# Four Strassen-Winograd column groups in each 14-tile FFN pass, with revised tensor-engine waits around the shared pair bank

A Trainium2 kernel in raw Bass, reviewed for correctness before it was run.

## The reference

~~~python
import math
import jax, jax.numpy as jnp
from jax import lax
import numpy as np
D_MODEL = 2048
BATCH = 1
SEQ = 256
DEPTH = 2
N_A = DEPTH // 2
N_B = DEPTH - N_A
POOL_WINDOWS = (2, 4, 8, 16)
N_POOL_GROUPS = len(POOL_WINDOWS)
POOL_GROUP = D_MODEL // N_POOL_GROUPS
N_HEADS = 16
QK_NOPE_DIM = 128
QK_ROPE_DIM = 64
QK_DIM = QK_NOPE_DIM + QK_ROPE_DIM
V_DIM = 128
Q_LORA_RANK = 512
KV_LORA_RANK = 512
ROPE_BASE = 10000.0
ATTN_SCALE = 1.0 / math.sqrt(QK_DIM)
Q_BLOCK = 128
FFN_MULT = 256
D_FF = ((8 * D_MODEL + 3 * FFN_MULT - 1) // (3 * FFN_MULT)) * FFN_MULT
NORM_EPS = 1e-6
POS_OFFSET_MAX = 4096
kernel_name = "yoco_pool_mla_hybrid"
def rms_norm(x, g):
    xf = x.astype(jnp.float32)
    y = xf * lax.rsqrt(jnp.mean(xf * xf, axis=-1, keepdims=True) + NORM_EPS)
    return (y * g.astype(jnp.float32)).astype(x.dtype)
def swiglu(h, w_gate, w_up, w_down):
    return (jax.nn.silu(h @ w_gate) * (h @ w_up)) @ w_down
def rope_tables(positions):
    half = QK_ROPE_DIM // 2
    inv_freq = ROPE_BASE ** (-jnp.arange(half, dtype=jnp.float32) / half)
    ang = positions.astype(jnp.float32)[..., None] * inv_freq
    return jnp.cos(ang), jnp.sin(ang)
def apply_rope(x, cos, sin):
    half = QK_ROPE_DIM // 2
    xf = x.astype(jnp.float32)
    x1, x2 = xf[..., :half], xf[..., half:]
    out = jnp.concatenate([x1 * cos - x2 * sin, x2 * cos + x1 * sin], axis=-1)
    return out.astype(x.dtype)
def multiscale_pool_mixer(h, pool_w, pool_scale):
    S = h.shape[1]
    hf = h.astype(jnp.float32)
    cs = jnp.cumsum(hf, axis=1)
    t = jnp.arange(S)
    outs = []
    for g, w in enumerate(POOL_WINDOWS):
        sl = slice(g * POOL_GROUP, (g + 1) * POOL_GROUP)
        c = cs[..., sl]
        c_prev = jnp.pad(c, ((0, 0), (w, 0), (0, 0)))[:, :S]
        count = jnp.minimum(t + 1, w).astype(jnp.float32)[None, :, None]
        diff = (c - c_prev) / count - hf[..., sl]
        outs.append(jnp.einsum('bsc,cd->bsd', diff.astype(h.dtype), pool_w[g]))
    return jnp.concatenate(outs, axis=-1) * pool_scale
def shared_mla_kv(h, w_kv_a, kv_latent_norm, w_kv_b, cos, sin):
    B, S, _ = h.shape
    kv = h @ w_kv_a
    c_kv = rms_norm(kv[..., :KV_LORA_RANK], kv_latent_norm)
    k_pe = apply_rope(kv[..., KV_LORA_RANK:], cos, sin)
    kv_up = (c_kv @ w_kv_b).reshape(B, S, N_HEADS, QK_NOPE_DIM + V_DIM)
    return kv_up[..., :QK_NOPE_DIM], k_pe, kv_up[..., QK_NOPE_DIM:]
def causal_mla_attention(q_nope, q_pe, k_nope, k_pe, v):
    S = q_nope.shape[1]
    outs = []
    for i in range(S // Q_BLOCK):
        s0, e = i * Q_BLOCK, (i + 1) * Q_BLOCK
        sc = (jnp.einsum('bqhd,bkhd->bhqk', q_nope[:, s0:e], k_nope[:, :e])
              + jnp.einsum('bqhr,bkr->bhqk', q_pe[:, s0:e], k_pe[:, :e]))
        sc = sc.astype(jnp.float32) * ATTN_SCALE
        mask = jnp.arange(e)[None, :] <= (s0 + jnp.arange(Q_BLOCK))[:, None]
        sc = jnp.where(mask, sc, -jnp.inf)
        p = jax.nn.softmax(sc, axis=-1).astype(v.dtype)
        outs.append(jnp.einsum('bhqk,bkhd->bqhd', p, v[:, :e]))
    return jnp.concatenate(outs, axis=1)
def mla_layer_mixer(h, w_q_a, q_latent_norm, w_q_b, w_o, k_nope, k_pe, v, cos, sin):
    B, S, _ = h.shape
    q = (rms_norm(h @ w_q_a, q_latent_norm) @ w_q_b).reshape(B, S, N_HEADS, QK_DIM)
    q_nope = q[..., :QK_NOPE_DIM]
    q_pe = apply_rope(q[..., QK_NOPE_DIM:], cos[:, :, None, :], sin[:, :, None, :])
    o = causal_mla_attention(q_nope, q_pe, k_nope, k_pe, v)
    return o.reshape(B, S, N_HEADS * V_DIM) @ w_o
def setup_inputs(seed: int = 0) -> dict:
    key = jax.random.key(seed)
    ks = jax.random.split(key, 24)
    f32 = jnp.float32
    def dense(k, shape, fan_in):
        return jax.random.normal(k, shape, f32) * (fan_in ** -0.5)
    def gain(k, shape):
        return 1.0 + 0.05 * jax.random.normal(k, shape, f32)
    x = jax.random.normal(ks[0], (BATCH, SEQ, D_MODEL), f32)
    positions = (jax.random.randint(ks[1], (BATCH, 1), 0, POS_OFFSET_MAX, dtype=jnp.int32)
                 + jnp.arange(SEQ, dtype=jnp.int32)[None, :])
    return {
        "x": x,
        "positions": positions,
        "pool_norm": gain(ks[2], (N_A, D_MODEL)),
        "pool_w": dense(ks[3], (N_A, N_POOL_GROUPS, POOL_GROUP, POOL_GROUP), POOL_GROUP),
        "pool_scale": gain(ks[4], (N_A, D_MODEL)),
        "kv_in_norm": gain(ks[5], (D_MODEL,)),
        "w_kv_a": dense(ks[6], (D_MODEL, KV_LORA_RANK + QK_ROPE_DIM), D_MODEL),
        "kv_latent_norm": gain(ks[7], (KV_LORA_RANK,)),
        "w_kv_b": dense(ks[8], (KV_LORA_RANK, N_HEADS * (QK_NOPE_DIM + V_DIM)), KV_LORA_RANK),
        "attn_norm": gain(ks[9], (N_B, D_MODEL)),
        "w_q_a": dense(ks[10], (N_B, D_MODEL, Q_LORA_RANK), D_MODEL),
        "q_latent_norm": gain(ks[11], (N_B, Q_LORA_RANK)),
        "w_q_b": dense(ks[12], (N_B, Q_LORA_RANK, N_HEADS * QK_DIM), Q_LORA_RANK),
        "w_o": dense(ks[13], (N_B, N_HEADS * V_DIM, D_MODEL), N_HEADS * V_DIM),
        "ffn_norm": gain(ks[14], (DEPTH, D_MODEL)),
        "w_gate": dense(ks[15], (DEPTH, D_MODEL, D_FF), D_MODEL),
        "w_up": dense(ks[16], (DEPTH, D_MODEL, D_FF), D_MODEL),
        "w_down": dense(ks[17], (DEPTH, D_FF, D_MODEL), D_FF),
        "final_norm": gain(ks[18], (D_MODEL,)),
    }
def reference(x, positions, pool_norm, pool_w, pool_scale, kv_in_norm, w_kv_a,
              kv_latent_norm, w_kv_b, attn_norm, w_q_a, q_latent_norm, w_q_b, w_o,
              ffn_norm, w_gate, w_up, w_down, final_norm):
    cos, sin = rope_tables(positions)
    k_nope = k_pe = v = None
    for l in range(DEPTH):
        if l == N_A:
            k_nope, k_pe, v = shared_mla_kv(rms_norm(x, kv_in_norm), w_kv_a,
                                            kv_latent_norm, w_kv_b, cos, sin)
        if l < N_A:
            x = x + multiscale_pool_mixer(rms_norm(x, pool_norm[l]), pool_w[l], pool_scale[l])
        else:
            b = l - N_A
            x = x + mla_layer_mixer(rms_norm(x, attn_norm[b]), w_q_a[b], q_latent_norm[b],
                                    w_q_b[b], w_o[b], k_nope, k_pe, v, cos, sin)
        x = x + swiglu(rms_norm(x, ffn_norm[l]), w_gate[l], w_up[l], w_down[l])
    return rms_norm(x, final_norm)
_drawn_inputs = setup_inputs
def setup_inputs(seed=0):
    import zlib
    import numpy as np
    out = dict(_drawn_inputs(seed))
    spreads = {}
    factors = {'kv_in_norm': 5.579, 'kv_latent_norm': 5.946, 'attn_norm': 8.0, 'q_latent_norm': 8.0}
    for name, (base, spread) in spreads.items():
        noise = np.random.default_rng([zlib.crc32(name.encode()), seed]).standard_normal(out[name].shape)
        drawn = base * np.exp(spread * noise) if base else spread * noise
        out[name] = __import__('jax').numpy.asarray(drawn.astype(out[name].dtype))
    for name, factor in factors.items():
        out[name] = (out[name] * factor).astype(out[name].dtype)
    return out
~~~

## The kernel before

This version passed the check below.

Parts that the change does not touch are left out, as marked.

~~~python
from contextlib import ExitStack
import numpy as np
import concourse.bass as bass
from concourse import mybir
F32 = mybir.dt.float32
F32R = mybir.dt.float32r
I32 = mybir.dt.int32
ALU = mybir.AluOpType
ACT = mybir.ActivationFunctionType
P = 128
SEQ = 256
D_MODEL = 2048
D_FF = 5632
WINDOWS = (2, 4, 8, 16)
HEADS = 16
NOPE, ROPE, V_DIM = 128, 64, 128
LATENT = 512
ATTN_SCALE = 1.0 / float(np.sqrt(NOPE + ROPE))
EPS = 1e-6
DT = D_MODEL // P
LT = LATENT // P
GROUPS = len(WINDOWS)
GT = DT // GROUPS
PAD = max(WINDOWS)
HG = HEADS // 2
WARM_UP = 8
X_CUTS = (0, 1, 2, 4, 8, 12, 16)
PASSES = 6
LAYER_PASSES = PASSES // 2
PASS_TILES = (16, 14, 14, 16, 14, 14)
PASS_GROUPS = (2, 3, 3, 2, 3, 3)
PASS_LEAD = (24, 4, 4, 24, 4, 4)
PASS_TAIL = 7
MIX_STEPS = 18
FH = PASS_TILES[-1]
RING_SLOTS = 8
PLAIN_SLOTS = 3
SPLIT_SLOTS = 4
TILES = 8
KTS = DT // 4
WIDE = 2 * P
COLS = 4 * P
LAST = D_MODEL // COLS
LAST_DT = DT - COLS // P
KPC = 2
LAST_CHUNKS = FH // KPC
Y_CUTS = (0, D_MODEL // 8, D_MODEL * 3 // 8, D_MODEL * 5 // 8, D_MODEL * 13 // 16, D_MODEL)
V_PIECES, A_PIECES = (0, 1, 2), (3, 4)
BODY = RING_SLOTS
C_IDENT = 0
C_MASK = C_IDENT + P
C_FREQ = C_MASK + 2 * P
C_SIGN = C_FREQ + 1
C_COLS = C_SIGN + 1
SPILL = P + PAD
BAND_IN = SPILL + P
B_FIRST, B_SECOND, B_LOW, B_COLS = 0, SEQ, SEQ + P, SEQ + P + PAD
G_POOL, G_SCALE, G_KV, G_ATTN, G_FFN0, G_FFN1, G_FINAL, G_LKV, G_LQ, G_COLS = (
    0, DT, 2 * DT, 3 * DT, 4 * DT, 5 * DT, 6 * DT, 7 * DT, 7 * DT + LT, 7 * DT + 2 * LT)
PRODUCTS = ("P1", "P5", "P6", "P2", "P7", "P3", "P4")
QUARTERS = ("W11", "W12", "W22", "W21")
READS = {"P1": "W11", "P5": "W11", "P6": "W11", "P2": "W21", "P7": "W12", "P3": "W22", "P4": "W21"}
def up_order(q):
    groups = PASS_GROUPS[q]
    seven = [("S", g, r, c) for g in range(groups) for r in PRODUCTS for c in range(2)]
    plain = [("P", p, c) for p in range(PASS_TILES[q] - 2 * groups) for c in range(4)]
    lead, tail = PASS_LEAD[q], PASS_TAIL
    order, mixed, done = plain[:lead], plain[lead:len(plain) - tail], 0
    for k, s in enumerate(seven):
        order.append(s)
        upto = (k + 1) * len(mixed) // len(seven)
        order += mixed[done:upto]
        done = upto
    return order + plain[len(plain) - tail:]
UP_ORDER = [up_order(q) for q in range(PASSES)]
PLAIN_TILES = [t - 2 * g for t, g in zip(PASS_TILES, PASS_GROUPS)]
PLAIN_BEFORE = [sum(PLAIN_TILES[:q]) for q in range(PASSES + 1)]
GROUPS_BEFORE = [sum(PASS_GROUPS[:q]) for q in range(PASSES + 1)]
UPS = [f"up{q}" for q in range(PASSES)]
DOWNS = [f"down{q}" for q in range(PASSES)]
def chunk_plan():
    chunks, tiles, c, t = {}, {}, 0, 0
    ffn = [((f"up{q}", len(UP_ORDER[q]), 2 * PLAIN_TILES[q]), (f"down{q}", 2 * DT, DT)) for q in range(PASSES)]
    first, second = sum(ffn[:LAYER_PASSES], ()), sum(ffn[LAYER_PASSES:], ())
    for name, nc_, nt in (
        ("pool", 2 * GROUPS, DT),
        *first,
        ("qa", 2 * LT, LT), ("kva", 2 * LT, LT), ("kpe", 2, 2),
        ("heads", 4 * HG, 8 * HG), ("wo", 2 * DT, DT),
        *second[:-1], (DOWNS[-1], 2 * LAST_DT, LAST_DT), ("last", LAST_CHUNKS, 2),
    ):
        chunks[name], tiles[name] = c, t
        c, t = c + nc_, t + nt
    chunks["end"] = c
    return chunks, tiles
CHUNK, TILE = chunk_plan()
def up_pass(n):
    for q in range(PASSES):
        if CHUNK[UPS[q]] <= n < CHUNK[DOWNS[q]]:
            return q
    return None
def up_step(n):
    q = up_pass(n)
    return None if q is None else UP_ORDER[q][n - CHUNK[UPS[q]]]
PLAIN_AT = [CHUNK[UPS[q]] + k for q in range(PASSES) for k, s in enumerate(UP_ORDER[q]) if s[0] == "P"]
PLAIN_NO = {n: k for k, n in enumerate(PLAIN_AT)}
GROUP_AT = {(GROUPS_BEFORE[q] + s[1], s[2], s[3]): CHUNK[UPS[q]] + k
            for q in range(PASSES) for k, s in enumerate(UP_ORDER[q]) if s[0] == "S"}
def raw_slot(n):
    s = up_step(n)
    if s is None:
        return n % RING_SLOTS
    if s[0] == "P":
        return RING_SLOTS + PLAIN_NO[n] % PLAIN_SLOTS
    return quarter_slot(READS[s[2]], s[3])
def quarter_slot(w, c):
    return 2 * QUARTERS.index(w) + c
def freed_by(g, w, c):
    return GROUP_AT[g, {"W11": "P2", "W12": "P7", "W22": "P3", "W21": "P4"}[w], c]
def wanted_by(g, w, c):
    return GROUP_AT[g, {"W11": "P1", "W12": "P1", "W22": "P5", "W21": "P2"}[w], c]
def up_loads(q):
    loads = []
    for k, s in enumerate(UP_ORDER[q]):
        n = CHUNK[UPS[q]] + k
        if s[0] == "P":
            before = PLAIN_NO[n] - PLAIN_SLOTS
            free = PLAIN_AT[before] if before >= 0 else 0
            loads.append((max(free, CHUNK[UPS[q]] - 1), n, ("chunk", n)))
    for g in range(GROUPS_BEFORE[q], GROUPS_BEFORE[q + 1]):
        for w in QUARTERS:
            for c in range(2):
                free = freed_by(g - 1, w, c) + (3 if w == "W11" else 0) if g > GROUPS_BEFORE[q] else 0
                if free == 0 and q % LAYER_PASSES == 0 and w in ("W22", "W21"):
                    free = CHUNK[UPS[q]] + MIX_STEPS + SPLIT_SLOTS
                loads.append((max(free, wanted_by(g, w, c) - 14, CHUNK[UPS[q]] - 1), wanted_by(g, w, c),
                              ("quarter", g, w, c)))
    return [load for _, _, load in sorted(loads, key=lambda x: x[:2])]
UP_LOADS = [up_loads(q) for q in range(PASSES)]
def load_numbers():
    numbers, count, order = {}, [0] * (RING_SLOTS + PLAIN_SLOTS), []
    for n in range(CHUNK["end"]):
        q = up_pass(n)
        if q is None:
            order.append(("chunk", n))
        elif n == CHUNK[UPS[q]]:
            order += UP_LOADS[q]
    for load in order:
        s = raw_slot(load[1]) if load[0] == "chunk" else quarter_slot(*load[2:])
        count[s] += 1
        numbers[load] = count[s]
    return numbers
LOAD_NO = load_numbers()
SQUARED = (DT, DT, LT, LT - 2, DT)
def squares_before(k):
    return sum(SQUARED[:k - 1])
def chunk_elems(n):
    for q, ph in enumerate(DOWNS):
        if CHUNK[ph] <= n < CHUNK[ph] + 2 * (LAST_DT if q == PASSES - 1 else DT):
            return PASS_TILES[q] // 2 * P
    if CHUNK["heads"] <= n < CHUNK["wo"] and (n - CHUNK["heads"]) % 4 == 0:
        return TILES * P // 2
    return TILES * P
def made(n):
    return n + 1 - CHUNK["up0"]
def plus(n, i, per):
    return n if i is None else i * per + n
def trunk(nc, xT, positions, consts, bands, gains, pool_first, pool_w, w_kv_a, w_k_pe, w_q_a, w_kv_k, w_kv_v, w_q_nope, w_q_pe,
          w_o, w_plain, w_group, w_down_first, w_down_rest, w_last, final_gain, out):
    with ExitStack() as ctx:
        def sem(name):
            return ctx.enter_context(nc.semaphore(name))
        def sb(name, shape, dt=F32):
            return ctx.enter_context(nc.sbuf_tensor(name, shape, dt))
        x = sb("x", [P, DT, SEQ])
        raw = sb("raw", [P, RING_SLOTS + PLAIN_SLOTS, TILES * P])
# ... lines 177 to 194 left out
        KB = 1024
# ... lines 196 to 241 left out
        END_CUTS = (0, COLS // 2, COLS)
        END_BANKS = (7, TILE[DOWNS[-1]] % 4)
        def last_bank(q, s):
            return 4 + 2 * (q % 2) + s
        ps = ctx.enter_context(nc.psum_tensor("ps", [P, 8, 512], F32))
        SCORES, HEADS_OUT, STATS = 4, 6, 7
        PAIR = 6
        MIXES = ("P5", "P6", "P7", "P3")
# ... lines 250 to 265 left out
        row_rstd_ready = sem("row_rstd_ready")
        part_copied = sem("part_copied")
        part_summed = sem("part_summed")
        part_gated = sem("part_gated")
        part_product = sem("part_product")
# ... lines 271 to 344 left out
        KV, Q = 0, 1
        INIT = 3
# ... lines 347 to 362 left out
        def _(sp):
            def load(n, src, i=None):
                s = n % RING_SLOTS
                before = n - RING_SLOTS
                if before >= 0 and up_pass(before) is not None:
# ... lines 368 to 372 left out
                    else:
                        sp.wait_ge(lo_ready, made(freed_by(g, w, c)))
                elif before >= 0:
                    sp.wait_ge(lo_ready, plus(made(before), i, BODY))
                sp.dma_start(raw[:, s, 0:chunk_elems(n)], src).then_inc(landed[s], 16)
# ... lines 378 to 451 left out
                    for c, w in enumerate((w_q_pe, w_q_nope, w_kv_k, w_kv_v)):
                        load(CHUNK["heads"] + 4 * g + c, w[plus(g, i, 2)], i)
            with sp.Fori(0, DT // 4) as i:
                for c in range(BODY):
                    load(CHUNK["wo"] + c, w_o[plus(2 * (c % 4) + c // 4, i, BODY)], i)
            for q in range(LAYER_PASSES, PASSES):
                ffn(q)
            for c in range(LAST_CHUNKS):
                load(CHUNK["last"] + c, w_last[c])
            for half in range(2):
                for done, k in ((y_done_v, 0), (y_done_a, 3), (y_done_v, 1), (y_done_a, 4), (y_done_v, 2)):
                    pieces = A_PIECES if k in A_PIECES else V_PIECES
                    sp.wait_ge(done, len(pieces) * half + pieces.index(k) + 1)
                    cols = slice(Y_CUTS[k], Y_CUTS[k + 1])
                    sp.dma_start(out[half, :, cols], y[:, half, cols]).then_inc(stored, 16)
            sp.wait_ge(stored, 2 * len(V_PIECES + A_PIECES) * 16)
        @block.tensor
        def _(pe):
            def product3(n, j, bank, moving, start, stop):
                s = n % SPLIT_SLOTS
                pe.matmul(ps[:, bank, :], w_hi[:, s, j * P:(j + 1) * P], moving, start=start, stop=False)
                return pe.matmul(ps[:, bank, 0:SEQ], w_lo[:, s, j * P:(j + 1) * P], moving[:, 0:SEQ],
                                 start=False, stop=stop)
            def product_one(n, j, bank, moving, start, stop):
                s = n % SPLIT_SLOTS
                dst = ps[:, bank, 0:SEQ]
                pe.matmul(dst, w_hi[:, s, j * P:(j + 1) * P], moving[:, 0:SEQ], start=start, stop=False)
                pe.matmul(dst, w_hi[:, s, j * P:(j + 1) * P], moving[:, SEQ:], start=False, stop=False)
                return pe.matmul(dst, w_lo[:, s, j * P:(j + 1) * P], moving[:, 0:SEQ], start=False, stop=stop)
            def bank_free(t, i=None, per=0):
                if t >= 4:
                    pe.wait_ge(evacuated, plus(t - 3, i, per))
            def long_tile(n, t, operand, kts, i=None, per=0, each=None, product=product3):
                for c in range(2):
                    pe.wait_ge(lo_ready, plus(made(n + c), i, BODY))
                    if c == 0:
                        bank_free(t, i, per)
                    for j in range(kts):
                        kt = c * kts + j
                        if each is not None:
                            each(kt)
                        mm = product(n + c, j, t % 4, operand[:, kt, :], kt == 0, kt == 2 * kts - 1)
                    mm.then_inc(chunks_used, 1)
            def first_tiles(n, t, xg_before, chunks=range(4)):
                for c in chunks:
                    half, m = c // 2, c % 2
                    pe.wait_ge(lo_ready, made(n + c))
                    if half == 0:
                        if t == TILE["up0"]:
                            pe.wait_ge(evacuated, GT + m + 1)
                        else:
                            bank_free(t + m)
                    for j in range(TILES):
                        kt = half * TILES + j
                        if m == 0:
                            pe.wait_ge(xg_ready, xg_before + kt + 1)
                        mm = product3(n + c, j, (t + m) % 4, xg[:, kt, :], kt == 0, kt == DT - 1)
                    mm.then_inc(chunks_used, 1)
            def sum_over_partitions(k, by_rows=False):
                pe.wait_ge(squares_added, squares_before(k + 1))
                pe.wait_ge(root_ready, k)
                mm = pe.matmul(ps[:, STATS, 0:SEQ], ones[:, :], square_sum[:, :], start=True, stop=not by_rows)
                if by_rows:
                    for s in range(2):
                        mm = pe.matmul(ps[:, STATS, SEQ + 2 * s:SEQ + 2 * s + 2], square_sum[:, s * P:(s + 1) * P],
                                       ones[:, 0:2], start=False, stop=(s == 1))
                mm.then_inc(stats_summed, 1)
            pe.wait_ge(ones_ready, 1)
            for _ in range(WARM_UP):
                pe.matmul(ps[:, SCORES, 0:P], ones[:, :], ones[:, :], start=True, stop=True)
            def pool_product(g, half):
                c = 2 * g + half
                for j in range(2):
                    kt = 2 * half + j
                    pe.wait_ge(w_part[c] if c < 2 and j == 0 else landed[c], 16)
                    pe.wait_ge(pool_gained, GT * g + kt + 1)
                    for s in range(2):
                        if kt == 0 and g == 3:
                            pe.wait_ge(z_ready, 2 * (g - 2) + s + 1)
                        mm = pe.matmul(ps[:, product_bank(g, s), :], x_pool[:, GT * g + kt, s * P:(s + 1) * P],
                                       raw[:, c, j * GT * P:(j + 1) * GT * P], start=(kt == 0), stop=(kt == GT - 1))
                mm.then_inc(chunks_used, 1)
            def token_squares():
                pe.wait_ge(quarter_ready, 4)
                for s in range(2):
                    mm = pe.matmul(ps[:, s, 0:2], x_square[:, DT - GT, s * P:(s + 1) * P], ones[:, 0:2],
                                   start=True, stop=True)
                mm.then_inc(stats_summed, 1)
            def mix(g):
                pe.wait_ge(z_ready, 2 * g + 2)
                for j in range(GT):
                    t = GT * g + j
                    if t >= 4 and t not in (12, 13):
                        pe.wait_ge(evacuated, t - 3)
                    bank = mix_bank(t)
                    first_hi, first_lo = (z[:, g % 2, 0, part, j * P:(j + 1) * P] for part in range(2))
                    second_hi, second_lo = (z[:, g % 2, 1, part, j * P:(j + 1) * P] for part in range(2))
                    pe.matmul(ps[:, bank, 0:SEQ], first_hi, band[:, g, B_FIRST:B_FIRST + SEQ], start=True, stop=False)
                    pe.matmul(ps[:, bank, 0:SPILL], first_lo, band[:, g, B_FIRST:B_FIRST + SPILL], start=False,
                              stop=False)
                    pe.matmul(ps[:, bank, 0:PAD], first_hi, band[:, g, B_LOW:B_LOW + PAD], start=False, stop=False)
                    pe.matmul(ps[:, bank, P:SEQ], second_hi, band[:, g, B_SECOND:B_SECOND + P], start=False,
                              stop=False)
                    pe.matmul(ps[:, bank, P:SEQ], second_lo, band[:, g, B_SECOND:B_SECOND + P], start=False,
                              stop=True).then_inc(mixed, 1)
            pool_product(0, 0)
            pool_product(0, 1)
            pool_product(1, 0)
            pool_product(1, 1)
            pool_product(2, 0)
            token_squares()
            pool_product(2, 1)
            pe.wait_ge(band_ready, 3)
            mix(0)
            pool_product(3, 0)
            pe.wait_ge(band_ready, 6)
            mix(1)
            pool_product(3, 1)
            mix(2)
            def plain_chunk(q, k):
                _, p, c = UP_ORDER[q][k]
                n, t, half = CHUNK[UPS[q]] + k, TILE[UPS[q]] + 2 * p + c // 2, c % 2
                pe.wait_ge(lo_ready, made(n))
                if half == 0:
                    bank_free(t)
                for j in range(TILES):
                    kt = half * TILES + j
                    mm = product3(n, j, t % 4, xg[:, kt, :], kt == 0, kt == DT - 1)
                mm.then_inc(chunks_used, 1)
            def group_chunk(q, k):
                _, number, r, c = UP_ORDER[q][k]
                n, g = CHUNK[UPS[q]] + k, GROUPS_BEFORE[q] + number
                s = n % SPLIT_SLOTS
                pe.wait_ge(lo_ready, made(n))
                if c == 0:
                    if r == "P1" and g >= 2:
                        pe.wait_ge(part_product, 4 * (g - 1))
                    elif r == "P5":
                        pe.wait_ge(mix_ready, 4 * (q // LAYER_PASSES + 1))
                        if g >= 1:
                            pe.wait_ge(part_summed, 3 * g)
                    elif r == "P6":
                        pe.wait_ge(part_copied, 3 * g + 1)
                    elif r == "P7":
                        pe.wait_ge(part_copied, 3 * g + 3)
                    elif r == "P3":
                        pe.wait_ge(part_copied, 3 * g + 2)
                    elif r == "P4":
                        pe.wait_ge(part_summed, 3 * g + 2)
                if r in ("P5", "P3"):
                    dst = ps[:, PAIR, 0:WIDE]
                elif r == "P2":
                    dst = ps[:, PAIR, WIDE:]
                else:
                    dst = ps[:, chain_bank(g), 0:WIDE]
                for j in range(KTS):
                    kt = c * KTS + j
                    if r in MIXES:
                        x_hi, x_lo = (mix_hi_lo[:, MIXES.index(r), kt, part, :] for part in range(2))
                    else:
                        first = P if r == "P4" else 0
                        of = kt if r == "P1" else TILES + kt
                        x_hi, x_lo = (xg[:, of, part * SEQ + first:part * SEQ + first + P] for part in range(2))
                    wh, wl = (w[:, s, j * WIDE:(j + 1) * WIDE] for w in (w_hi, w_lo))
                    pe.matmul(dst, x_hi, wh, start=(kt == 0 and r in ("P1", "P5")), stop=False,
                              skip_group_check=True)
                    pe.matmul(dst, x_hi, wl, start=False, stop=False, skip_group_check=True)
                    mm = pe.matmul(dst, x_lo, wh, start=False, stop=(kt == TILES - 1),
                                   skip_group_check=True)
                mm.then_inc(chunks_used, 1)
            def turn_parts(g):
                pe.wait_ge(part_product, 4 * g + 4)
                if g >= 1:
                    pe.wait_ge(group_ready, g)
                else:
                    pe.wait_ge(const_landed, 16)
                for k, at in enumerate((0, 3, 1, 2)):
                    mm = pe.transpose(ps[:, STATS, k * P:(k + 1) * P], part[:, at, P:], const[:, C_IDENT:C_IDENT + P])
                mm.then_inc(part_turned, 1)
            def act_wait(q, kt):
                groups = PASS_GROUPS[q]
                if kt >= 2 * groups:
                    pe.wait_ge(act_ready, PLAIN_BEFORE[q] + kt - 2 * groups + 1)
                elif kt % 2 == 0:
                    pe.wait_ge(group_ready, GROUPS_BEFORE[q] + kt // 2 + 1)
            def ffn(q, xg_before=None, stats=None):
                n0, t0 = CHUNK[UPS[q]], TILE[UPS[q]]
                begin = 0
                if q % LAYER_PASSES == 0:
                    begin = 4
                    if q == 0:
                        first_tiles(n0, t0, xg_before, (0,))
                        mix(GROUPS - 1)
                        first_tiles(n0, t0, xg_before, (1, 2, 3))
                    else:
                        first_tiles(n0, t0, xg_before)
                for k in range(begin, len(UP_ORDER[q])):
                    if stats is not None and k == 5:
                        sum_over_partitions(stats, by_rows=True)
                    g = ended(q, k - 4, "P4")
                    if g is not None:
                        turn_parts(g)
                    if UP_ORDER[q][k][0] == "P":
                        plain_chunk(q, k)
                    else:
                        group_chunk(q, k)
                n0, t0, kts = CHUNK[DOWNS[q]], TILE[DOWNS[q]], PASS_TILES[q] // 2
                if q == PASSES - 1:
                    return
                long_tile(n0, t0, act, kts, each=lambda kt: act_wait(q, kt))
                for d in range(1, 4):
                    long_tile(n0 + 2 * d, t0 + d, act, kts)
                with pe.Fori(0, DT // 4 - 1) as i:
                    for d in range(4):
                        long_tile(n0 + BODY + 2 * d, t0 + 4 + d, act, kts, i, 4)
            ffn(0, 0, 1)
            ffn(1)
            ffn(2)
            for m in range(LT):
                long_tile(CHUNK["qa"] + 2 * m, TILE["qa"] + m, xg, TILES,
                          each=(lambda kt: pe.wait_ge(xg_ready, DT + kt + 1)) if m == 0 else None)
                if m == 0:
                    sum_over_partitions(2)
            for m in range(LT):
                long_tile(CHUNK["kva"] + 2 * m, TILE["kva"] + m, xk, TILES,
                          each=(lambda kt: pe.wait_ge(xg_ready, 2 * DT + kt + 1)) if m == 0 else None)
                if m == 1:
                    sum_over_partitions(3)
            def latent_stats():
                pe.wait_ge(squares_added, squares_before(5))
                pe.wait_ge(root_ready, 4)
                pe.matmul(ps[:, STATS, 0:SEQ], ones[:, :], square_sum[:, :], start=True, stop=False)
                pe.wait_ge(pair_squared, 1)
                pe.matmul(ps[:, STATS, 0:SEQ], ones[:, :], lat_square[:, 0, :], start=False,
                          stop=True).then_inc(stats_summed, 1)
            long_tile(CHUNK["kpe"], TILE["kpe"], xk, TILES, each=lambda kt: latent_stats() if kt == TILES + 3 else None,
                      product=product_one)
            def key_part(g, i=None):
                n, t = CHUNK["heads"] + 4 * g + 2, TILE["heads"] + 8 * g + 4
                pe.wait_ge(lo_ready, plus(made(n), i, BODY))
                for m in (1, 0):
                    bank_free(t + m if m == 0 and g > 0 else t - 3, i, 16)
                    for kt in range(LT):
                        if m == 1 and g == 0:
                            pe.wait_ge(lat_ready, LT + kt + 1)
                        mm = product_one(n, m * LT + kt, (t + m) % 4, latent[:, KV, kt, :], kt == 0, kt == LT - 1)
                mm.then_inc(chunks_used, 1)
            def value_part(g, i=None):
                n, t = CHUNK["heads"] + 4 * g + 3, TILE["heads"] + 8 * g + 6
                s = n % SPLIT_SLOTS
                pe.wait_ge(lo_ready, plus(made(n), i, BODY))
                for m in range(2):
                    bank_free(t + m, i, 16)
                    dst = ps[:, (t + m) % 4, 0:2 * V_DIM]
                    for kt in range(LT):
                        wh = w_hi[:, s, kt * 2 * V_DIM:(kt + 1) * 2 * V_DIM]
                        wl = w_lo[:, s, kt * 2 * V_DIM:(kt + 1) * 2 * V_DIM]
                        c_hi = latent[:, KV, kt, m * P:(m + 1) * P]
                        c_lo = latent[:, KV, kt, SEQ + m * P:SEQ + (m + 1) * P]
                        pe.matmul(dst, c_hi, wh, start=(kt == 0), stop=False)
                        pe.matmul(dst, c_hi, wl, start=False, stop=False)
                        mm = pe.matmul(dst, c_lo, wh, start=False, stop=(kt == LT - 1))
                mm.then_inc(chunks_used, 1)
            def query_rope_part(g, i=None):
                n, t = CHUNK["heads"] + 4 * g, TILE["heads"] + 8 * g
                pe.wait_ge(lo_ready, plus(made(n), i, BODY))
                bank_free(t, i, 16)
                for kt in range(LT):
                    mm = product_one(n, kt, rope_bank(g), latent[:, Q, kt, :], kt == 0, kt == LT - 1)
                mm.then_inc(chunks_used, 1)
            def query_part(g, i=None):
                n, t = CHUNK["heads"] + 4 * g + 1, TILE["heads"] + 8 * g + 2
                pe.wait_ge(lo_ready, plus(made(n), i, BODY))
                for m in (1, 0):
                    bank_free(t + m if m == 0 or g > 0 else t - 3, i, 16)
                    for kt in range(LT):
                        mm = product_one(n, m * LT + kt, (t + m) % 4, latent[:, Q, kt, :], kt == 0, kt == LT - 1)
                mm.then_inc(chunks_used, 1)
            def scores(g, hh, i=None):
                b = g % 2
                if hh == 0:
                    pe.wait_ge(evacuated, plus(TILE["heads"] + 8 * g + 6, i, 16))
                    pe.wait_ge(qpe_ready, plus(g + 1, i, 2))
                    if g == 0:
                        pe.wait_ge(kpe_ready, 2)
                    if g >= 1:
                        pe.wait_ge(probT_split, plus(g, i, 2))
                bank = ps[:, SCORES + hh, :]
                first, k_both = slice(0, P), k_buf[:, b, hh, :].rearrange("p (o t) -> p o t", o=2)
                apart = bank.rearrange("p (c t) -> p c t", c=4)[:, 0:4:3, :]
                pe.matmul(apart, q_buf[:, b, hh, 0:P], k_both[:, :, 0:P], start=True, stop=False)
                pe.matmul(bank[:, first], q_buf[:, b, hh, SEQ:SEQ + P], k_buf[:, b, hh, 0:P], start=False, stop=False)
# ... lines 744 to 885 left out
        def _(sc):
            def split(n, i=None):
# ... lines 888 to 894 left out
                else:
                    g, of, c = GROUPS_BEFORE[up_pass(n)] + step[1], step[2], step[3]
                    if of == "P5":
                        sc.wait_ge(first_sum, 2 * g + c + 1)
                    elif of == "P6":
                        sc.wait_ge(second_sum, 2 * g + c + 1)
                    elif of == "P7":
                        sc.wait_ge(third_sum[c], 16 * (g + 1))
                    elif of == "P4":
                        sc.wait_ge(fourth_sum[c], 16 * (g + 1))
                    else:
# ... lines 906 to 975 left out
            def plain_act(q, p):
                sc.wait_ge(product_ready, PLAIN_BEFORE[q] + p + 1)
                nc.scalar.activation(act[:, 2 * PASS_GROUPS[q] + p, 0:SEQ], product[:, :], ACT.Copy).then_inc(act_hi, 1)
            def part_copy(q, k, g, at, src):
                sc.wait_ge(chunks_used, done_at(q, k))
                if g >= 1:
                    sc.wait_ge(part_turned, g)
                nc.scalar.activation(part[:, at, :], src, ACT.Copy).then_inc(part_copied, 1)
            def part_gate(q, g, number, at, minus, s):
                sc.wait_ge(row_rstd_ready, q // LAYER_PASSES + 1)
                sc.wait_ge(part_summed, 3 * g + number)
                nc.scalar.activation(part[:, at, 0:P], part[:, at, 0:P], ACT.Silu,
                                     scale=row_rstd[:, minus, s, :]).then_inc(part_gated, 1)
# ... lines 989 to 1002 left out
            def ffn(q, stats=None):
                for k in range(len(UP_ORDER[q])):
# ... lines 1005 to 1011 left out
                    for at in times(q, k):
# ... lines 1013 to 1028 left out
                        if g is not None:
                            part_copy(q, at, g, 1, ps[:, chain_bank(g), 0:WIDE])
                        g = ended(q, at - 1, "P2")
                        if g is not None:
                            part_gate(q, g, 1, 0, 0, 0)
# ... lines 1034 to 1255 left out
        def _(ve):
# ... lines 1257 to 1345 left out
            def split_up(n):
# ... lines 1347 to 1351 left out
                if step[2] == "P1":
                    add_quarter(g, "W12", step[3], first_sum)
                elif step[2] == "P5":
                    add_quarter(g, "W22", step[3], second_sum)
            def plain_sums(q, p):
# ... lines 1357 to 1367 left out
            def plain_act(q, p):
                f = 2 * PASS_GROUPS[q] + p
                ve.wait_ge(act_hi, PLAIN_BEFORE[q] + p + 1)
                nc.vector.tensor_tensor(act[:, f, SEQ:], product[:, :], act[:, f, 0:SEQ].bitcast(F32),
                                        ALU.subtract).then_inc(act_ready, 1)
            def part_sum(q, k, g, copied, at, src):
                ve.wait_ge(chunks_used, done_at(q, k))
                ve.wait_ge(part_copied, 3 * g + copied)
                nc.vector.tensor_tensor(part[:, at, :], src, part[:, at, :], ALU.add).then_inc(part_summed, 1)
            def part_times(g, number, at, minus, s):
                ve.wait_ge(part_gated, 4 * g + number)
# ... lines 1379 to 1402 left out
            def mix_step(q, k):
                if k == 6:
                    ve.wait_ge(chunks_used, CHUNK["up0"])
                    corner(q, 4, 0, 0)
                elif k == 7:
                    corner(q, 6, 0, 1)
                elif k == 8:
                    corner(q, 7, TILES, 1)
                elif k == 9:
                    mix_sum(q, 0, 7, 7, 6, ALU.subtract)
                elif k == 10:
                    mix_sum(q, 1, 6, 4, 6, ALU.subtract)
                elif k == 11:
                    mix_sum(q, 2, 4, 4, 7, ALU.add)
                elif k == 12:
                    mix_low(q, 0)
                elif k == 13:
                    corner(q, 5, TILES, 0)
                elif k == 14:
                    mix_low(q, 1)
                elif k == 15:
                    mix_sum(q, 3, 5, 4, 5, ALU.subtract)
                elif k == 16:
                    mix_low(q, 2)
                elif k == MIX_STEPS - 1:
                    mix_low(q, 3)
            def row_rstd_of(layer):
# ... lines 1430 to 1439 left out
            def ffn(q, stats=None, xg_before=None):
                for k in range(len(UP_ORDER[q])):
# ... lines 1442 to 1446 left out
                    for at in times(q, k):
# ... lines 1448 to 1454 left out
                        if p is not None:
                            plain_sums(q, p)
                        g = ended(q, at, "P2")
                        if g is not None:
                            part_sum(q, at, g, 1, 0, ps[:, PAIR, WIDE:])
# ... lines 1460 to 1463 left out
                        if g is not None:
                            part_sum(q, at, g, 3, 1, ps[:, PAIR, 0:WIDE])
                        g = ended(q, at - 2, "P2")
                        if g is not None:
                            part_times(g, 1, 0, 0, 0)
# ... lines 1469 to 1740 left out
        def _(gp):
# ... lines 1742 to 1798 left out
            def group_sums(q):
                for g in range(GROUPS_BEFORE[q], GROUPS_BEFORE[q + 1]):
# ... lines 1801 to 1803 left out
                    for c in range(2):
                        gp.wait_ge(lo_ready, made(GROUP_AT[g, "P2", c]))
                        add_quarter("W21", "W11", c, fourth_sum[c])
            start_sum(1)
# ... lines 1808 to 1850 left out
def shape_constants():
# ... lines 1852 to 1857 left out
    c[:, C_FREQ] = np.tile(freq, P // half)
    c[:, C_SIGN] = np.tile(np.repeat([-1.0, 1.0], half), P // ROPE)
# ... lines 1860 to 1872 left out
def kernel(**inputs):
# ... lines 1874 to 1887 left out
    for q in range(PASSES):
        layer = q // LAYER_PASSES
        for step in UP_ORDER[q]:
            if step[0] == "P":
                _, p, c = step
                of_up, part = c // 2, c % 2
                if q % LAYER_PASSES == 0 and p == 0:
                    of_up, part = part, of_up
                w = halves[("w_gate", "w_up")[of_up]][layer, part, :, :, starts[q] + 2 * PASS_GROUPS[q] + p]
                plain_rows.append(w.transpose(1, 0, 2).reshape(P, TILES * P))
        for g in range(PASS_GROUPS[q]):
            for quarter in QUARTERS:
                part, second = int(quarter[1]) - 1, int(quarter[2]) - 1
# ... lines 1901 to 1935 left out
    args = [nc.dram_tensor(k, v.shape, mybir.dt.from_np(v.dtype), kind="ExternalInput").ap()
            for k, v in arrays.items()]
    out = nc.dram_tensor("out", (2, P, D_MODEL), F32, kind="ExternalOutput").ap()
# ... lines 1939 to 1942 left out
~~~

## The change

The change moves more of each feed-forward up projection onto the seven-product scheme. Passes of 14 tiles now run four groups and six plain tiles, where they ran three groups and eight plain tiles. Fewer plain chunks are left to space the products, so the tensor engine now waits for the copy of P5 before P2 writes the pair bank. It also waits for the P2 sum before P3 returns to that bank.

~~~diff
--- before.py
+++ after.py
@@ -27,9 +27,9 @@
 X_CUTS = (0, 1, 2, 4, 8, 12, 16)
 PASSES = 6
 LAYER_PASSES = PASSES // 2
 PASS_TILES = (16, 14, 14, 16, 14, 14)
-PASS_GROUPS = (2, 3, 3, 2, 3, 3)
+PASS_GROUPS = (2, 4, 4, 2, 4, 4)
 PASS_LEAD = (24, 4, 4, 24, 4, 4)
 PASS_TAIL = 7
 MIX_STEPS = 18
 FH = PASS_TILES[-1]
@@ -593,10 +593,12 @@
                     elif r == "P6":
                         pe.wait_ge(part_copied, 3 * g + 1)
                     elif r == "P7":
                         pe.wait_ge(part_copied, 3 * g + 3)
+                    elif r == "P2":
+                        pe.wait_ge(part_copied, 3 * g + 2)
                     elif r == "P3":
-                        pe.wait_ge(part_copied, 3 * g + 2)
+                        pe.wait_ge(part_summed, 3 * g + 1)
                     elif r == "P4":
                         pe.wait_ge(part_summed, 3 * g + 2)
                 if r in ("P5", "P3"):
                     dst = ps[:, PAIR, 0:WIDE]
~~~

## The check

The check is the build for the chip, then a run in the instruction-level simulator with its race detector on. The run must end, and the outputs must be finite and agree with the reference within bounds. The ways it can end:

A. it passes
B. a data race: two accesses to the same memory (SBUF, PSUM or DRAM) that nothing orders, a PSUM bank conflict among them
C. a semaphore race: a wait that different increments can meet, or an increment or clear that is not ordered with a wait and can change what the wait sees
D. deadlock or hang: instructions wait on each other for ever, whether the build finds the cycle, the simulator stops, or the run times out
E. NaN or inf turns up in an output or on the way
F. wrong values: finite, but they differ from the reference by more than the check allows
G. a read of memory that was never written or still holds another tile's data, or an access out of bounds
H. the build refuses the kernel: no space, an operand or instruction that the hardware rules do not allow, or a check of the builder such as low-precision accumulation
I. the chip stops the program with an error

## The review, before the run

**New schedule.** Passes 1, 2, 4 and 5 hold 24 plain chunks: 4 lead, 13 mixed, 7 tail. They hold 56 group chunks. The old rule `(k + 1) * 21 // 42` put a plain chunk after every product. The new one inserts plain chunks only after group indices 4, 8, 12, 17, 21, 25, 30, 34, 38, 43, 47, 51 and 55. The gap from a product's last chunk to the third group chunk after it shrinks from 5 steps to 3 or 4. Any ordering that rested on that gap through `lo_ready` is suspect.

**PAIR bank.** P5 and P3 write `0:WIDE`; P2 writes `WIDE:`. The Trainium skill's PSUM page makes simultaneous access by two engines to one bank and quadrant a collision, even on disjoint columns.
- Copies run in the order P1, P5, P6, so `3 * g + 2` is P5's copy. P2 now waits for it.
- The first sum reads P2, and P3 now waits `part_summed, 3 * g + 1`. Dropping P3's copy wait is safe because P2 took it earlier in the same queue.
- The next P5 waits `part_summed, 3 * g`, which covers the third sum.
- P2 has no start. P5's start clears the whole bank's written bits, so P2 still overwrites.

**Chain bank.**
- P6 waits for copy 1, P7 for copy 3, and P4 for sum 2.
- P1 waits `part_product, 4 * (g - 1)`, which covers group g-2 if the two chain banks alternate.
- All of these are explicit.

**New waits and cycles.** P3c0 comes at least 3 steps after P2 ends. With four split slots, the splitting engines can run to step b+3 while the PE is blocked at b. An event that follows a split of up to 6 steps after P2's end therefore still resolves. P2's wait has the same margin.

**Least trusted place: the turn between groups.** Let P4 end at step e.
- The next P1 now ends at e+2 (it was e+3), and its `part_copy` waits `part_turned, g`.
- The PE turns at e+4, after P5c0 or a plain chunk. That turn needs all four `part_product` increments.
- If P4's gate ran on ACT two or more events after P4, it would sit behind the blocked copy and deadlock.
- P2 uses sum, gate, product at offsets 0, 1, 2. P4 has no sum, so offsets of at most 1 and 2 are expected, and both fit. That code is not shown.
- P6c0 is at e+5 or later, after the turn, so its wait on copy 1 can be met.

**Loads.**
- Every quarter's wait step precedes its use. W11 is keyed to P2+3, and the next P1 is at least 8 steps after P2.
- W12 has at least 6 steps, W22 at least 6 and W21 at least 8.
- Sorting by wait step prevents head-of-line cycles.
- P7 and P4 splits wait for `third_sum` and `fourth_sum`, so weight sums made by GpSimd keep explicit ordering.

**Counts.**
- An up pass has 80 chunks (was 74), and `down1` starts at 196. Slots come from `n % 8` and `n % 4`, and the loops step by 8.
- Tile offsets move by multiples of 4 (to 68, 84, 96 in the first layer), so `t % 4` banks hold.
- `GROUPS_BEFORE` becomes 0, 2, 6, 10, 12, 16, 20, and all visible indexing derives from it.
- The last P4 ends eight plain chunks before the pass ends, so its turn still falls inside the pass.
- `act_wait` covers kt 0, 2, 4 and 6 for four groups.

**Buffers.**
- `part` is rewritten only after `part_turned`.
- Bank 7 is reused only after `group_ready`.
- Plain tiles are now spaced further apart than before, so their bank reuse is easier.
- The visible buffer sizes do not depend on the group count.

**Numerics.** Group tiles rise from 16 to 20 of 44 per layer. The products keep the same hi/lo split, so the extra rounding should be modest.

Chances: A 73%, B 9%, C 2%, D 9%, E 1%, F 3%, G 1%, H 1%, I 1%.

Forecast: A

## The result

The version passed the check. It also gave the right result on a Trainium2 chip.

## An earlier try

An earlier version of this change failed with a data race:

~~~text
PsumBankConflict: PSUM bank conflict (core 0): PE WRITE(ps) and the earlier Activation READ(ps) both use PSUM bank 6, partitions 0-31, and nothing orders them: the earlier instruction is Activation instruction #301 and engine PE is only synchronized with Activation instructions through #300. Two engines may not access one 2048-byte PSUM bank within the same 32-partition quadrant at the same time, reads included and whether or not their bytes overlap (here partitions 0-127 on Activation and 0-127 on PE): the bank is one single-ported RAM per partition and the hardware does not arbitrate. On trn2 the NEFF runs to completion and NRT reports TRAINIUM_NC_ERROR_TYPE_PSUM_COLLISION (NRT_EXEC_COMPLETED_WITH_ERR, code 1004), a colliding read can return corrupted data and a colliding Activation or DVE write is mostly dropped; measured for every pairing of a PE write, an Activation read or write and a DVE read or write in one block, clean across quadrants and across banks. Order the two with a semaphore wait, or put them on different banks. (neuron-cc's scheduler fences such pairs, in a pass concourse does not run; Tile serializes the accesses to each PSUM bank.)
[cut]
~~~

From that version to this one:

~~~diff
--- before.py
+++ after.py
@@ -588,20 +588,22 @@
                         pe.wait_ge(part_product, 4 * (g - 1))
                     elif r == "P5":
                         pe.wait_ge(mix_ready, 4 * (q // LAYER_PASSES + 1))
                         if g >= 1:
                             pe.wait_ge(part_summed, 3 * g)
                     elif r == "P6":
                         pe.wait_ge(part_copied, 3 * g + 1)
                     elif r == "P7":
                         pe.wait_ge(part_copied, 3 * g + 3)
+                    elif r == "P2":
+                        pe.wait_ge(part_copied, 3 * g + 2)
                     elif r == "P3":
-                        pe.wait_ge(part_copied, 3 * g + 2)
+                        pe.wait_ge(part_summed, 3 * g + 1)
                     elif r == "P4":
                         pe.wait_ge(part_summed, 3 * g + 2)
                 if r in ("P5", "P3"):
                     dst = ps[:, PAIR, 0:WIDE]
                 elif r == "P2":
                     dst = ps[:, PAIR, WIDE:]
                 else:
                     dst = ps[:, chain_bank(g), 0:WIDE]
                 for j in range(KTS):
~~~

## Which parts matter

Each of these was run through the same check:

- the change without its part at lines 31 to 31 (from `PASS_GROUPS = (2, 3, 3, 2, 3, 3)`) of the kernel before: passed the check
- the change without its part at lines 597 to 598 (from `elif r == "P3":`) of the kernel before: failed with a data race ("PsumBankConflict: PSUM bank conflict (core 0): PE WRITE(ps) and the earlier Activation READ(ps) both use PSUM bank 6, partitions 0-31, and nothing orders them: the earlier instruction is Activation instruction #301 and engine PE is only synchronized with Activation instructions through #300. Two engines may not access one 2048-byte PSUM bank within the same 32-partition quadrant at the same time, reads included and whether or not their bytes overlap (here partitions 0-127 on Activation and 0-127 on PE): the bank is one single-ported RAM per partition and")

## Why

**What decides it.** The run without the part at lines 597 to 598 keeps `PASS_GROUPS = (2, 4, 4, 2, 4, 4)` with the old waits. It failed with the same bank conflict as the earlier try. The run with the old `PASS_GROUPS` and the new waits passed. So four groups in the 14-tile passes need at least one of the two new waits, which were taken out together, and the old schedule still passes the check with both.

**P5 copy against P2, bank 6.** `PAIR = 6`, so the reported bank is the pair bank. P5 and P3 write `ps[:, PAIR, 0:WIDE]` and P2 writes `ps[:, PAIR, WIDE:]`. The columns are disjoint, but the message says that this does not matter.

The old code gave P2 no wait of its own beyond `pe.wait_ge(lo_ready, made(n))`. P3 did wait for `3 * g + 2`, which by the counts is P5's copy. The tensor-engine write left uncovered against that copy is therefore P2. Now `pe.wait_ge(part_copied, 3 * g + 2)` orders it directly.

**Why the old schedule passed.** In a three-group pass, 21 plain chunks were mixed among 42 group chunks, one after every product. P2's first chunk came five steps after P5's last. With 13 among 56 the distance is 4, 4, 3 and 4 steps in the four groups of a pass. The two-group passes keep five.

The message says the tensor engine is synchronized through Activation #300 and the read is #301. That fits a copy placed just behind the last split that P2's `lo_ready` covers. The copy's place in the Activation stream is left out, so this mechanism is inferred, and the group that failed first is not settled.

**P2 sum against P3, bank 6.** VectorE reads `ps[:, PAIR, WIDE:]` in the first `part_sum`. P3 writes the same bank, now behind `pe.wait_ge(part_summed, 3 * g + 1)`. The distance from P2's last chunk to P3's first shrank in the same way, from five steps to 4, 4, 3 and 4.

Dropping P3's wait on `part_copied` is safe, because P2 took that wait earlier in the same in-order stream. Whether the schedule fails with only P2's wait added was not run.

**P3 sum against the next P5.** `pe.wait_ge(part_summed, 3 * g)` covers all three sums of the previous group, at any spacing.

**Written bits.** P2 runs with `start=False`. The Trainium skill's page "PSUM — Partial Sum Buffer" says that a first matmul clears the bits of the whole bank over the quadrants it writes. P5's `start` therefore leaves P2's columns clear, and P2's first write overwrites. Product order keeps P5 ahead of P2.

**No cycle from the new waits.** At the tightest place, let P5 end at step b and P2 begin at b+3. The tensor engine has then finished b+2, so with `SPLIT_SLOTS = 4` splits may run to b+6. A copy that follows the split of b+4 is still reached before the tensor engine must move on. P3 has the same margin behind P2. A wait placed so that its holder needed a split beyond those four slots would have hung; not run.

**Counts.** A changed pass has 80 up chunks in place of 74. `CHUNK`, `GROUP_AT`, `UP_LOADS` and `LOAD_NO` are all built from `UP_ORDER`, so slots and load numbers follow. A column-group count written by hand in the visible waits could have broken this. There is none.

**Not settled.** The margin in values against the reference is not shown, and neither is any timing.

## On a chip

The version also gave the right result on a Trainium2 chip, but neither that nor the simulator pass tells whether the added tensor-engine waits cost more time than the saved products return; nothing shown bears on that. The page "PSUM — Partial Sum Buffer" of the Trainium skill says that reads near the edge of an overlap can be wrong without any error, so the ordering rests on the waits in the code and not on one good run.

## The review in hindsight

The forecast was right. The deciding step was the schedule count: "The gap from a product's last chunk to the third group chunk after it shrinks from 5 steps to 3 or 4. Any ordering that rested on that gap through `lo_ready` is suspect." It then went through the pair bank access by access and found a direct wait for each: P5's copy before P2, P2's sum before P3, and the previous group's sums before P5. The failing run without lines 597 to 598 confirms that the two new waits, taken together, carry the change; P5's wait was there before.

It also checked how far the splitters can run while a new wait holds the tensor engine, which a bank check alone would have missed.

The place named as least trusted, the turn between groups, caused no trouble. The review rested there on offsets that it said were not shown, and the run supplied what the visible code could not. "P6c0 is at e+5 or later" is looser than the count gives, since it is e+6 at all three turns within a pass. The conclusion does not change.

## What to carry to other kernels

When a change packs a schedule more tightly, recount the steps between each PSUM read and the next write to that bank, and look for pairs that only a split-ahead distance was ordering. Check by bank and not by column: matmuls into one half of a bank conflict with a copy out of the other half when both use the same partitions and nothing orders them. Give each such pair a direct wait on the reader's semaphore, then check with the number of split slots that the reader can still get there while the tensor engine waits.
